# A change to a kernel

A Trainium2 kernel in Tile for eight cores. Each change is traced through the code before it is run; then its result is given, and at the end why.

## The inputs

From the reference program:

~~~python
D_MODEL = 1024
BATCH = 1
SEQ = 512
DEPTH = 2
CHUNK = 64
N_META = 16
WINDOW = 128
WINDOW_CHUNKS = WINDOW // CHUNK
HEAD_DIM = 64
ATTN_WIDTH = D_MODEL // 2
N_Q_HEADS = ATTN_WIDTH // HEAD_DIM
N_KV_HEADS = max(1, N_Q_HEADS // 4)
GQA_GROUP = N_Q_HEADS // N_KV_HEADS
KV_WIDTH = N_KV_HEADS * HEAD_DIM
ROPE_THETA = 10000.0
POOL_WIDTH = D_MODEL - ATTN_WIDTH
POOL_SIZES = (2, 4, 8, 16)
N_POOL_GROUPS = len(POOL_SIZES)
POOL_GROUP = POOL_WIDTH // N_POOL_GROUPS
IN_WIDTH = ATTN_WIDTH + 2 * KV_WIDTH + POOL_WIDTH
MIX_WIDTH = ATTN_WIDTH + POOL_WIDTH
D_FF = ((8 * D_MODEL // 3 + 127) // 128) * 128
CONV_WIDTH = 3
EPS = 1e-6
NEG_INF = -1e30
kernel_name = "hymba_swa_sink_pool_convffn"
_drawn_inputs = setup_float32
def setup_float32(seed: int = 0) -> dict:
    key = jax.random.key(0)
    ks = jax.random.split(key, 17)
    def nrm(k, shape, scale):
        return scale * jax.random.normal(k, shape, jnp.float32)
    return {
        "x": nrm(ks[0], (BATCH, SEQ, D_MODEL), 1.0),
        "meta_tokens": nrm(ks[1], (N_META, D_MODEL), 1.0),
        "attn_norm_g": 1.0 + nrm(ks[2], (DEPTH, D_MODEL), 0.02),
        "w_in": nrm(ks[3], (DEPTH, D_MODEL, IN_WIDTH), D_MODEL ** -0.5),
        "q_norm_g": 1.0 + nrm(ks[4], (DEPTH, HEAD_DIM), 0.02),
        "k_norm_g": 1.0 + nrm(ks[5], (DEPTH, HEAD_DIM), 0.02),
        "sinks": nrm(ks[6], (DEPTH, N_Q_HEADS), 0.5),
        "w_pool": nrm(ks[7], (DEPTH, N_POOL_GROUPS, POOL_GROUP, POOL_GROUP), POOL_GROUP ** -0.5),
        "pool_scale": 1.0 + nrm(ks[8], (DEPTH, POOL_WIDTH), 0.02),
        "w_out": nrm(ks[9], (DEPTH, MIX_WIDTH, D_MODEL), MIX_WIDTH ** -0.5),
        "ffn_norm_g": 1.0 + nrm(ks[10], (DEPTH, D_MODEL), 0.02),
        "w_gate": nrm(ks[11], (DEPTH, D_MODEL, D_FF), D_MODEL ** -0.5),
        "w_up": nrm(ks[12], (DEPTH, D_MODEL, D_FF), D_MODEL ** -0.5),
        "conv_w": nrm(ks[13], (DEPTH, CONV_WIDTH, D_FF), CONV_WIDTH ** -0.5),
        "conv_b": nrm(ks[14], (DEPTH, D_FF), 0.01),
        "w_down": nrm(ks[15], (DEPTH, D_FF, D_MODEL), D_FF ** -0.5),
    }
def setup_float32(seed=0):
    import zlib
    import numpy as np
    out = dict(_drawn_inputs(seed))
    spreads = {}
    factors = {'attn_norm_g': 3.397,
     'q_norm_g': 8.0,
     'k_norm_g': 8.0,
     'sinks': 8.0,
     'pool_scale': 3.806,
     'ffn_norm_g': 2.938,
     'conv_b': 8.0}
    for name, (base, spread) in spreads.items():
        noise = np.random.default_rng([zlib.crc32(name.encode()), seed]).standard_normal(out[name].shape)
        drawn = base * np.exp(spread * noise) if base else spread * noise
        out[name] = __import__('jax').numpy.asarray(drawn.astype(out[name].dtype))
    for name, factor in factors.items():
        out[name] = (out[name] * factor).astype(out[name].dtype)
    return out
def setup_inputs():
    return {k: jnp.asarray(v).astype(jnp.bfloat16) for k, v in setup_float32(0).items()}
~~~

## The kernel

This version passes the check below. Parts that the changes do not touch are left out, as marked.

~~~python
import numpy as np
import ml_dtypes
from concourse import mybir
import concourse.bass as bass
from concourse.replica_groups import PhysicalAddress, get_dma_mask_from_physical, logical_to_physical_core_id
F32 = mybir.dt.float32
BF = mybir.dt.bfloat16
ACT = mybir.ActivationFunctionType
ALU = mybir.AluOpType
AX = mybir.AxisListType
G8 = [list(range(8))]
CORES = ("core_a", "core_b", "hbm")
DEPTH, D, T, OWN, META, HID = 2, 1024, 80, 64, 16, 352
EPS = 1e-6
POOLS = (2, 4, 8, 16)
HT = (128, 128, 96)
def input_shard_spec():
    return {
        "x": (None, CORES, None),
        "w_gate": (None, None, CORES),
        "w_up": (None, None, CORES),
        "w_down": (None, CORES, None),
        "conv_w": (None, None, CORES),
        "conv_b": (None, CORES),
    }
# ... lines 26 to 31 left out
    mask = np.zeros((8, 1, 145), np.float32)
# ... lines 33 to 64 left out
    return sel.astype(bf), rope, amat.astype(bf), ahalo.astype(bf), mask.astype(bf), perm, blk.astype(bf), np.eye(128, dtype=np.float32)
def kernel(tc, ins, outs):
    nc = tc.nc
    out = outs[0]
    sel_t, rope_t, a_t, ah_t, mask_t, perm_t, blk_t, eye_t = [nc.inline_tensor(a, name=f"tab{i}") for i, a in enumerate(_tables())]
    eyeb_t = nc.inline_tensor(np.eye(128).astype(ml_dtypes.bfloat16), name="tabeyeb")
    import contextlib
    with contextlib.ExitStack() as es:
        cst = es.enter_context(tc.sbuf_pool(name="cst", bufs=1))
        wts = es.enter_context(tc.sbuf_pool(name="wts", bufs=1))
        wk = es.enter_context(tc.sbuf_pool(name="wk", bufs=2))
        wk1 = es.enter_context(tc.sbuf_pool(name="wk1", bufs=1))
        psp = es.enter_context(tc.psum_pool(name="psp", bufs=1))
        def ps(shape, dt=F32, *, bank):
            n = 1
            for s in shape[1:]:
                n *= s
            full = psp.tile([128, 512], F32, name=f"ps{bank}")
            ap = full[:] if dt == F32 else full[:].bitcast(dt)
            ap = ap[0:shape[0], 0:n]
            if len(shape) == 3:
                ap = ap.rearrange("p (a b) -> p a b", b=shape[2])
            elif len(shape) == 4:
                ap = ap.rearrange("p (a b c) -> p a b c", b=shape[2], c=shape[3])
            return ap
        mm = nc.tensor.matmul
        V, S, P = nc.vector, nc.scalar, nc.gpsimd
        ET = mybir.EngineType
        es.enter_context(tc.manual_schedule(engines={ET.PE, ET.Activation, ET.DVE, ET.SP}))
        SYNC = mybir.DependencyInfo(mybir.DependencyClass.Sync, mybir.DependencyReason.DATA)
        def after(dma, gate):
            tc.add_manual_dep(dma.ins, gate.ins.name, SYNC, reason="load order")
        def bc(ap, shape):
            return ap.to_broadcast(shape)
        xt = cst.tile([T, D], BF, name="xt")
        eyeb = cst.tile([128, 128], BF, name="eyeb")
        stg = cst.tile([4, 128], BF, name="stg")
        sks = cst.tile([2, 8], BF, name="sks")
        sta = cst.tile([16, 128], BF, name="sta")
        stb = cst.tile([48, 128], BF, name="stb")
        V.memset(stb[:], 0.0)
        nc.sync.dma_start(out=xt[0:64, :], in_=ins["x"][0])
        nc.sync.dma_start(out=xt[64:80, :], in_=ins["meta_tokens"][:, :])
        S.dma_start(out=eyeb[:], in_=eyeb_t[:, :])
        S.dma_start(out=sta[:], in_=ins["attn_norm_g"].rearrange("l (k p) -> (l k) p", p=128))
        S.dma_start(out=stg[2:4, 0:64], in_=ins["k_norm_g"][:, :])
        S.dma_start(out=stg[0:2, 0:64], in_=ins["q_norm_g"][:, :])
        S.dma_start(out=sks[:, 0:8], in_=ins["sinks"][:, :])
        pidP = nc.gpsimd.partition_id()
        W = []
        for l in range(DEPTH):
            W.append(dict(
                win=wts.tile([128, 8, 768], BF, name=f"win{l}"),
                wq=wts.tile([128, 8, 4, 2, 64], BF, name=f"wq{l}"),
                wout=wts.tile([128, 8, D], BF, name=f"wout{l}"),
                wpool=wts.tile([128, 4, 128], BF, name=f"wpool{l}"),
                wg=wts.tile([128, 8, 384], BF, name=f"wg{l}"),
                wu=wts.tile([128, 8, HID], BF, name=f"wu{l}"),
                wd=wts.tile([128, 3, D], BF, name=f"wd{l}"),
            ))
        rope = cst.tile([128, 2, T], F32, name="rope")
        amat = cst.tile([T, 4, T], BF, name="amat")
        ahal = cst.tile([16, 4, T], BF, name="ahal")
        mrow = cst.tile([1, 145], BF, name="mrow")
        perm = cst.tile([128, 128], F32, name="perm")
        blk = cst.tile([128, 128], BF, name="blk")
        eye = cst.tile([128, 128], F32, name="eye")
        sel = cst.tile([8, 5, 128], BF, name="sel")
        def ld_kv(l, ks):
            src = ins["w_in"][l].rearrange("(k p) c -> p k c", p=128)
            return nc.sync.dma_start(out=W[l]["win"][:, ks, 0:256], in_=src[:, ks, 512:768])
        def ld_u(l, ks):
            src = ins["w_in"][l].rearrange("(k p) c -> p k c", p=128)
            return nc.sync.dma_start(out=W[l]["win"][:, ks, 256:768], in_=src[:, ks, 768:1280])
        QT = []
        def ld_q(l, ks):
            src = ins["w_in"][l].rearrange("(k p) c -> p k c", p=128)
            i = len(QT)
            qt = wk1.tile([128, 4, 512], BF, name=f"qt{i}", tag=("xall0", "xall1", "ys0", "ys1")[i])
            QT.append(qt)
            return nc.sync.dma_start(out=qt[:], in_=src[:, ks, 0:512])
        def cp_q(l, half, eng):
            ks = slice(4 * half, 4 * half + 4)
            for a in range(2):
                dst = W[l]["wq"][:, ks, :, a, :]
                src = QT[2 * l + half][:, :, 256 * a:256 * a + 256].rearrange("p k (s d) -> p k s d", d=64)
                if eng is S:
                    S.activation(dst, src, ACT.Copy)
                else:
                    eng.tensor_copy(dst, src)
        def ld_wpool(l):
            return nc.sync.dma_start(out=W[l]["wpool"][:], in_=ins["w_pool"][l].rearrange("g c d -> c g d"))
        def ld_wout_hi(l):
            wo = ins["w_out"][l]
            return [nc.sync.dma_start(out=W[l]["wout"][:, k:k + 2, :], in_=wo[128 * k:128 * k + 256, :].rearrange("(k p) c -> p k c", p=128))
                    for k in (4, 6)]
        def ld_wout_lo(l, aa=(0, 1)):
            wo = ins["w_out"][l]
            return [nc.sync.dma_start(out=W[l]["wout"][64 * a:64 * a + 64, 0:4, :],
                                      in_=wo[256 * a:256 * a + 256, :].rearrange("(s d) c -> d s c", d=64)) for a in aa]
        def ld_gu(l):
            return [nc.sync.dma_start(out=W[l][n][:, :, 0:HID], in_=ins[s][l].rearrange("(k p) c -> p k c", p=128))
                    for n, s in (("wg", "w_gate"), ("wu", "w_up"))]
        def ld_d(l):
            return [nc.sync.dma_start(out=W[l]["wd"][:, 0:2, :], in_=ins["w_down"][l, 0:256, :].rearrange("(k p) c -> p k c", p=128)),
                    nc.sync.dma_start(out=W[l]["wd"][0:96, 2, :], in_=ins["w_down"][l, 256:352, :])]
        K0, K1 = slice(0, 4), slice(4, 8)
        S.preload_act_table_set("natural_log_exp_and_others")
# ... lines 173 to 177 left out
        P.dma_start(out=rope[:], in_=rope_t[bass.ds(pidP, 1)].rearrange("o p a t -> (o p) a t"))
        P.dma_start(out=perm[:], in_=perm_t[:, :])
        P.dma_start(out=blk[:], in_=blk_t[:, :])
        P.dma_start(out=mrow[:], in_=mask_t[bass.ds(pidP, 1)].rearrange("o p t -> (o p) t"))
        P.dma_start(out=sel[:], in_=sel_t[:, :, :])
        P.dma_start(out=amat[:], in_=a_t[bass.ds(pidP, 1)].rearrange("o p a t -> (o p) a t"))
        P.dma_start(out=ahal[:], in_=ah_t[bass.ds(pidP, 1)].rearrange("o p a t -> (o p) a t"))
        P.dma_start(out=stb[16:24, :], in_=ins["pool_scale"].rearrange("l (k p) -> (l k) p", p=128))
        P.dma_start(out=stb[0:16, :], in_=ins["ffn_norm_g"].rearrange("l (k p) -> (l k) p", p=128))
        for b in range(3):
            P.dma_start(out=stb[24 + 6 * b:30 + 6 * b, 0:HT[b]],
                        in_=ins["conv_w"].rearrange("l i h -> (l i) h")[:, 128 * b:128 * b + HT[b]])
            P.dma_start(out=stb[42 + 2 * b:44 + 2 * b, 0:HT[b]], in_=ins["conv_b"][:, 128 * b:128 * b + HT[b]])
        ones = cst.tile([128, 128], BF, name="ones")
        V.memset(ones[:], 1.0)
        onesd = cst.tile([128, 128], BF, name="onesd")
        V.memset(onesd[:], 1.0 / 128)
        pmx = cst.tile([128, T + 1], BF, name="pmx")
        V.memset(pmx[:], 0.0)
        gat = cst.tile([128, 3, 18], BF, name="gat")
        gat2 = cst.tile([128, 530], BF, name="gat2")
        V.memset(gat[:, :, 0:2], 0.0)
        wz = cst.tile([128, 512], BF, name="wz")
        V.memset(wz[:], 0.0)
        pidV = nc.vector.partition_id()
        kall = cst.tile([128, 9, 64], F32, name="kall")
        vall = cst.tile([64, 9, 128], BF, name="vall")
        uall = cst.tile([16, 9, 512], BF, name="uall")
# ... lines 206 to 208 left out
        def spin(n, bank):
            wp = ps([128, 512], bank=bank)
            for i in range(n):
                mm(wp, lhsT=wz[:, 0:128], rhs=wz[:], start=(i == 0), stop=(i == n - 1))
        spin(5, 0)
        h = wk.tile([128, 8, T], F32, name="h")
        xps = []
        for half in range(2):
            xp = ps([128, 4, T], BF, bank=1 + half)
            for k in range(4):
                kk = half * 4 + k
                nc.tensor.transpose(xp[:, k, :], xt[:, kk * 128:kk * 128 + 128], eyeb[0:T, 0:T])
            xps.append(xp)
        sap = ps([128, 16], BF, bank=3)
        nc.tensor.transpose(sap, sta[:], eyeb[0:16, 0:16])
        spin(4, 4)
        vec = cst.tile([128, 16], F32, name="vec")
        vgs = cst.tile([128, 6], F32, name="vgs")
        V.tensor_copy(vec[:], sap)
        V.tensor_copy(h[:, 0:4, :], xps[0])
        S.activation(h[:, 4:8, :], xps[1], ACT.Copy)
        qg = cst.tile([128, 2], F32, name="qg")
        snt = cst.tile([8, 2], BF, name="snt")
        vecb = cst.tile([128, 48], F32, name="vecb")
        def late_stg():
            V.tensor_copy(stg[:, 64:128], stg[:, 0:64])
            stp = ps([128, 6], BF, bank=6)
            nc.tensor.transpose(stp[:, 0:4], stg[:], eyeb[0:4, 0:4])
            nc.tensor.transpose(stp[0:8, 4:6], sks[:], eyeb[0:2, 0:2])
            V.tensor_copy(vgs[:, 0:4], stp[:, 0:4])
            V.tensor_copy(snt[:], stp[0:8, 4:6])
            V.tensor_scalar(qg[:], vgs[:, 0:2], 0.125, None, op0=ALU.mult)
        def late_vecb():
            sbp = ps([128, 48], BF, bank=2)
            nc.tensor.transpose(sbp, stb[:], eyeb[0:48, 0:48])
            V.tensor_copy(vecb[:], sbp)
        def norm_in(h, l, a, b, hg, hi, lo, sq, part):
            ks = slice(a, b)
            if part == 0:
                V.tensor_tensor(hg[:, ks, :], h[:, ks, :], bc(vec[:, 8 * l + a:8 * l + b].unsqueeze(2), [128, b - a, T]), ALU.mult)
                r = S.activation(hi[:, ks, :], hg[:, ks, :], ACT.Copy)
                S.activation(sq[:, ks, :], h[:, ks, :], ACT.Square)
                return r
            else:
                V.tensor_tensor(lo[:, ks, :], hg[:, ks, :], hi[:, ks, :], ALU.subtract)
        def rms_tiles():
            return (wk1.tile([128, 8, T], F32, name="hg"), wk1.tile([128, 8, T], BF, name="hi"),
                    wk1.tile([128, 8, T], BF, name="lo"), wk1.tile([128, 8, T], BF, name="sq"))
        hg, hi, lo, sq = rms_tiles()
        norm_in(h, 0, 0, 4, hg, hi, lo, sq, 0)
        hii = norm_in(h, 0, 4, 8, hg, hi, lo, sq, 0)
        norm_in(h, 0, 0, 4, hg, hi, lo, sq, 1)
        norm_in(h, 0, 4, 8, hg, hi, lo, sq, 1)
        cp_q(0, 0, V)
        d = ld_u(0, K0)
        after(d, hii)
        ld_u(0, K1)
        ld_wpool(0)
        def sinks_and_mask(l):
            sc = [ps([128, 2, 145], bank=6), ps([128, 307], bank=7)]
            sm = sc[1][:, 290:307]
            sc[1] = sc[1][:, 0:290].rearrange("p (a b) -> p a b", b=145)
            for a in range(2):
                for pr in range(2):
                    mm(sc[a][:, pr, 80:145], lhsT=ones[0:1, :], rhs=mrow[:, 80:145], start=(pr == 0), stop=False, skip_group_check=True)
                    mm(sc[a][:, pr, 144:145], lhsT=sel[:, 2 * a + pr, :], rhs=snt[:, l:l + 1], start=False, stop=True, skip_group_check=True)
            mm(sm[:, 16:17], lhsT=sel[:, 4, :], rhs=snt[:, l:l + 1], start=False, stop=True, skip_group_check=True)
            return sc, sm
        for l in range(DEPTH):
            w = W[l]
# ... lines 279 to 281 left out
            ms = ps([128, T], bank=1)
            def kmm(src, k, first, end):
                mm(kp, lhsT=w["win"][:, k, 0:128], rhs=src[:, k, :], start=first, stop=end)
            def qmm(src, k, first, end, ss=range(4)):
                for s in ss:
                    mm(qp[s // 2][:, s % 2, :], lhsT=w["wq"][:, k, s].rearrange("p a d -> p (a d)"), rhs=src[:, k, :],
                       start=(first and s % 2 == 0), stop=end, skip_group_check=True)
            vp = ps([T, 128], bank=4)
            up = ps([T, 512], bank=5)
            def vmm(k):
                mm(vp, lhsT=hi[:, k, :], rhs=w["win"][:, k, 128:256], start=(k == 0), stop=(k == 7))
            def umm(k):
                mm(up, lhsT=hi[:, k, :], rhs=w["win"][:, k, 256:768], start=(k == 0), stop=(k == 7))
            et = wk1.tile([128, T], BF, name="et")
            ks_ = wk1.tile([128, T], F32, name="ks")
            sqk = wk1.tile([128, T], BF, name="sqk")
            for k in range(4):
                kmm(hi, k, k == 0, False)
            if l == 0:
                for k in range(4):
                    kmm(lo, k, False, False)
            else:
                for k in range(4):
                    qmm(hi, k, k == 0, False)
# ... lines 306 to 311 left out
                    kmm(lo, k, False, False)
            for k in range(4, 8):
                kmm(lo, k, False, k == 7)
            for k in range(8):
                mm(ms, lhsT=ones[:], rhs=sq[:, k, :], start=(k == 0), stop=(k == 7))
            if l == 0:
                late_stg()
                for k in range(4):
                    qmm(hi, k, k == 0, False)
            S.activation(ks_[:], kp, ACT.Copy, scale=vgs[:, 2 + l:3 + l])
            S.activation(sqk[:], kp, ACT.Square)
            V.tensor_scalar(et[:], ms, EPS / D, EPS * EPS, op0=ALU.mult, op1=ALU.add)
            if l == 1:
                for k in range(4):
# ... lines 326 to 338 left out
            if l == 1:
                for k in range(4, 8):
                    vmm(k)
            else:
                for k in range(4):
                    qmm(lo, k, False, False)
            fk = wk1.tile([128, T], F32, name="fk")
            S.activation(fk[:], msk, ACT.Ln)
            S.activation(fk[:], fk[:], ACT.Exp, scale=-0.5)
            rt = wk1.tile([T, 1], F32, name="rt")
            S.activation(rt[:], mst, ACT.Ln, scale=1.0 / EPS)
            S.activation(rt[:], rt[:], ACT.Exp, scale=-0.5)
            t1k = wk1.tile([128, T], F32, name="t1k")
            t2k = wk1.tile([128, T], F32, name="t2k")
            kf = wk1.tile([128, 144], F32, name="kf")
            V.tensor_tensor(t1k[:], ks_[:], rope[:, 0, :], ALU.mult)
            if l == 0:
                cp_q(0, 1, V)
            V.tensor_tensor(t2k[:], rok, rope[:, 1, :], ALU.mult)
            V.tensor_tensor(t1k[:], t1k[:], t2k[:], ALU.add)
            kfi = V.tensor_tensor(kf[:, 0:80], t1k[:], fk[:], ALU.mult)
            if l == 0:
                for k in range(8):
# ... lines 362 to 367 left out
            qs = wk1.tile([128, 4, T], F32, name="qs")
            sqq = wk1.tile([128, 4, T], BF, name="sqq")
            t1 = wk1.tile([128, 4, T], F32, name="t1")
            t2 = wk1.tile([128, 4, T], F32, name="t2")
            fq = wk1.tile([128, 4, T], F32, name="fq")
            CP = (slice(0, 2), slice(2, 4))
# ... lines 374 to 394 left out
            us = wk1.tile([T, 512], BF, name="us")
            qf = wk1.tile([128, 4, 64], F32, name="qf")
            qm = wk1.tile([128, 4, META], F32, name="qm")
            vs = wk1.tile([T, 128], BF, name="vs")
# ... lines 399 to 405 left out
            with tc.collective(replica_groups=G8, shared_outs=[kall[:], vall[:], uall[:]], sems=3) as cc:
                ik = cc.remote_dma_broadcast_einops(kall[:, 1:9, :], kf[:, 0:64], remote_sem=cc.sems[2], repeat="R p f -> S p R f")
                cc.wait_inc(cc.sems[2], ik, acquire=[kall[:]])
                V.tensor_copy(kf[:, 80:144], kall[:, bass.ds(pidV, 1), :].squeeze(1))
                V.tensor_tensor(qm[:], t1[:, :, 64:80], fq[:, :, 64:80], ALU.mult)
                V.tensor_scalar(vs[:], vp, rt[:], None, op0=ALU.mult)
                iv = cc.remote_dma_broadcast_einops(vall[:, 1:9, :], vs[0:64, :], remote_sem=cc.sems[0], repeat="R p f -> S p R f")
                iu = cc.remote_dma_broadcast_einops(uall[:, 1:9, :], us[48:64, :], remote_sem=cc.sems[1], repeat="R p f -> S p R f")
                cc.wait_inc(cc.sems[0], iv, acquire=[vall[:]])
                cc.wait_inc(cc.sems[1], iu, acquire=[uall[:]])
            if l == 0:
                d = ld_wout_hi(0)
# ... lines 418 to 425 left out
            vpr = wk1.tile([64, 128], BF, name="vpr")
# ... lines 427 to 430 left out
            negm = wk1.tile([128, 5], F32, name="negm")
            for a in range(2):
                A = slice(64 * a, 64 * a + 64)
# ... lines 434 to 436 left out
            for a in range(2):
                A = slice(64 * a, 64 * a + 64)
                mm(sm[A, 0:16], lhsT=qm[A].rearrange("p s t -> p (s t)"), rhs=kf[A, 64:80], start=False, stop=True, skip_group_check=True)
            pj = wk1.tile([128, 4, 145], BF, name="pj")
            den = wk1.tile([128, 5], F32, name="den")
# ... lines 442 to 453 left out
            pds = wk1.tile([128, 4, T], BF, name="pds")
            mix = wk1.tile([128, 8, T], BF, name="mix")
            pt = [None, None]
            pt2 = [None, None]
            pts = wk1.tile([T, 5, 128], BF, name="pts")
            pts2 = wk1.tile([64, 4, 128], BF, name="pts2")
            pmn = wk1.tile([128, T], BF, name="pmn")
            OP = ((0, 4), (4, 6), (6, 8))
            def outp(hf, ks):
                a, b = OP[hf]
                for k in ks:
                    for m in range(a, b):
                        mm(ops[hf][:, m - a, :], lhsT=w["wout"][:, k, 128 * m:128 * m + 128], rhs=mix[:, k, :],
                           start=(k == 4 and m == a), stop=(k == 3), skip_group_check=True)
            def pv(a):
                A = slice(64 * a, 64 * a + 64)
                mm(opa[a][A, :, 0:64], lhsT=vs[:, A], rhs=pts[:, 2 * a:2 * a + 2, :], start=True, stop=False)
                mm(opa[a][A, :, 0:64], lhsT=vpr[:, A], rhs=pts2[:, 2 * a:2 * a + 2, :], start=False, stop=True)
            def nrm(j):
                a, i = j // 2, j % 2
                V.tensor_scalar(pj[:, j, 0:144], pj[:, j, 0:144], rcp[:, j:j + 1], None, op0=ALU.mult)
                if i == 0:
                    pt[a] = ps([T, 2 + a, 128], BF, bank=(1, 4)[a])
                    pt2[a] = ps([64, 2, 128], BF, bank=(2, 0)[a])
                nc.tensor.transpose(pt[a][:, i, :], pj[:, j, 0:80], eyeb[:])
                nc.tensor.transpose(pt2[a][:, i, :], pj[:, j, 80:144], eyeb[:])
            def pcopy(a):
                if a == 0:
                    S.activation(pts[:, 0:2, :], pt[a], ACT.Copy)
                else:
                    V.tensor_copy(pts[:, 2:5, :], pt[a])
                S.activation(pts2[:, 2 * a:2 * a + 2, :], pt2[a], ACT.Copy)
            rcp = wk1.tile([128, 5], F32, name="rcp")
            def rec(j):
                V.reciprocal(rcp[:, j:j + 1], den[:, j:j + 1])
# ... lines 489 to 511 left out
            for c in range(2):
                A = slice(64 * c, 64 * c + 64)
                mm(opa[c][A, :, 64:80], lhsT=vs[:, A], rhs=pts[:, 4, A], start=True, stop=True)
            V.tensor_copy(mix[0:64, 0:4, :], opa[0][0:64])
            S.activation(mix[64:128, 0:4, :], opa[1][64:128], ACT.Copy)
            outp(1, (4, 5, 6, 7))
            outp(2, (4, 5, 6, 7))
            h2 = wk1.tile([128, 8, T], F32, name="h2")
            for hf in range(3):
                outp(hf, (0, 1, 2, 3))
            sq2 = wk1.tile([128, 8, T], BF, name="sq2", tag="sq")
            hg2 = wk1.tile([128, 8, T], F32, name="hg2", tag="hg")
            ms2 = ps([128, T], bank=3)
            for hf, (a, b) in enumerate(OP):
                ks = slice(a, b)
                V.tensor_tensor(h2[:, ks, :], h[:, ks, :], ops[hf], ALU.add)
                S.activation(sq2[:, ks, :], h2[:, ks, :], ACT.Square)
                for k in range(a, b):
                    mm(ms2, lhsT=ones[:], rhs=sq2[:, k, :], start=(k == 0), stop=(k == 7))
            for hf in range(2):
                ks = slice(4 * hf, 4 * hf + 4)
                V.tensor_tensor(hg2[:, ks, :], h2[:, ks, :],
                                bc(vecb[:, 8 * l + 4 * hf:8 * l + 4 * hf + 4].unsqueeze(2), [128, 4, T]), ALU.mult)
            h = h2
            spin(6, 5)
            r2 = wk1.tile([128, T], F32, name="r2")
            S.activation(r2[:], ms2, ACT.Ln, bias=EPS, scale=1.0 / D)
            S.activation(r2[:], r2[:], ACT.Exp, scale=-0.5)
            S.preload_act_table_set("gelu_and_others")
            xh = [wk1.tile([128, 4, 64], BF, name=f"xh{i}") for i in range(2)]
            xm = wk1.tile([128, 8, META], BF, name="xm")
            xall = [wk1.tile([128, 8, 256], BF, name=f"xall{i}") for i in range(2)]
            for i in range(2):
                V.tensor_tensor(xh[i][:], hg2[:, 4 * i:4 * i + 4, 0:64], bc(r2[:, 0:64].unsqueeze(1), [128, 4, 64]), ALU.mult)
            xmi = V.tensor_tensor(xm[:], hg2[:, :, 64:80], bc(r2[:, 64:80].unsqueeze(1), [128, 8, META]), ALU.mult)
            with tc.collective(replica_groups=G8, shared_outs=[xall[0][:], xall[1][:]], sems=2) as cc:
                inc = [cc.remote_dma_broadcast_einops(xall[i][:], xh[i][:].rearrange("p k t -> p (k t)"), remote_sem=cc.sems[i],
                                                      repeat="R p f -> S p R f") for i in range(2)]
                for i in range(2):
                    cc.wait_inc(cc.sems[i], inc[i], acquire=[xall[i][:]])
            if not last:
                d = ld_d(0)
                after(d[0], xmi)
                ld_q(1, K0)
                ld_q(1, K1)
                ld_kv(1, K0)
                ld_kv(1, K1)
                ld_u(1, K0)
                ld_u(1, K1)
                ld_wpool(1)
                nc.sync.dma_start(out=eye[:], in_=eye_t[:, :])
            else:
                oall = [wts.tile([64, 8, 128 * n], BF, name=f"oall{i}", tag=("win0", "wg0", "wu0")[i]) for i, n in enumerate((4, 2, 2))]
                for o in oall:
                    P.memset(o[:].rearrange("p r f -> p (r f)").bitcast(F32), 0.0)
            PC = ((0, 4), (4, 6), (6, 8)) if last else ((0, 4), (4, 7), (7, 8))
            gps = [ps([128, 512], bank=i) for i in range(6)]
            def gmm(j, i):
                wt = w["wg"] if j < 3 else w["wu"]
                cs = slice(128 * (j % 3), 128 * (j % 3) + (64 if j == 5 else 128))
                xv = xall[i][:].rearrange("p r (k t) -> p k r t", k=4)
                for k in range(4):
                    first, end = i == 0 and k == 0, i == 1 and k == 3
                    if j == 5:
                        for c in range(2):
                            mm(gps[5][64 * c:64 * c + 64, 0:256], lhsT=wt[:, 4 * i + k, cs], rhs=xv[:, k, 4 * c:4 * c + 4], start=first, stop=end)
                    else:
                        mm(gps[j], lhsT=wt[:, 4 * i + k, cs], rhs=xv[:, k], start=first, stop=end)
            cw = lambda j, i: vecb[0:HT[j], 24 + 6 * j + 3 * l + i:25 + 6 * j + 3 * l + i]
            cb = lambda j: vecb[0:HT[j], 42 + 2 * j + l:43 + 2 * j + l]
            mps = ps([128, 6, META], bank=6)
            for j in range(3 if last else 6):
                wt = w["wg"] if j < 3 else w["wu"]
                n = HT[j % 3]
                cs = slice(128 * (j % 3), 128 * (j % 3) + n)
                for k in range(8):
                    mm(mps[0:n, j, :], lhsT=wt[:, k, cs], rhs=xm[:, k, :], start=(k == 0), stop=(k == 7))
            S.activation(gat[:, 0:2, 2:18], mps[:, 0:2, :], ACT.Copy)
            S.activation(gat[0:96, 2, 2:18], mps[0:96, 2, :], ACT.Copy)
            S.activation(gat2[0:96, 16:18], mps[0:96, 2, 14:16], ACT.Copy)
            S.activation(w["wg"][:, :, 352:384], w["wu"][:, :, 320:352], ACT.Copy)
            b2 = wk1.tile([128, 2, 2], F32, name="b2")
            for j in range(2):
                V.tensor_scalar(b2[:, j, :], gat[:, j, 16:18], cw(j, 0), None, op0=ALU.mult)
                V.scalar_tensor_tensor(b2[:, j, 0:1], gat[:, j, 17:18], cw(j, 1), b2[:, j, 0:1], op0=ALU.mult, op1=ALU.add)
            dg = wk1.tile([128, 3, 128], BF, name="dg")
            for j in (2,):
                n = HT[j]
                for i in range(3):
                    V.tensor_scalar(dg[0:n, i, 0:n], eyeb[0:n, 0:n], cw(j, i), None, op0=ALU.mult)
            hid = wk1.tile([128, 3, 528], BF, name="hid")
            if not last:
                cm = wk1.tile([128, 3, META], F32, name="cm")
                gm = wk1.tile([128, 3, META], F32, name="gm")
                for j in range(3):
                    n = HT[j]
                    V.tensor_scalar(cm[0:n, j, :], gat[0:n, j, 0:16], cw(j, 0), cb(j), op0=ALU.mult, op1=ALU.add)
                    V.scalar_tensor_tensor(cm[0:n, j, :], gat[0:n, j, 1:17], cw(j, 1), cm[0:n, j, :], op0=ALU.mult, op1=ALU.add)
                    V.scalar_tensor_tensor(cm[0:n, j, :], gat[0:n, j, 2:18], cw(j, 2), cm[0:n, j, :], op0=ALU.mult, op1=ALU.add)
                S.activation(gm[:, 0:2, :], cm[:, 0:2, :], ACT.Gelu)
                S.activation(gm[0:96, 2, :], cm[0:96, 2, :], ACT.Gelu)
                V.tensor_tensor(hid[:, 0:2, 0:16], gm[:, 0:2, :], mps[:, 3:5, :], ALU.mult)
                V.tensor_tensor(hid[0:96, 2, 0:16], gm[0:96, 2, :], mps[0:96, 5, :], ALU.mult)
                cp_q(1, 0, V)
                cp_q(1, 1, V)
            for j in range(6):
                gmm(j, 0)
                if j == 3 and not last:
                    ym = wk1.tile([128, 8, META], BF, name="ym")
                    ymr = wk1.tile([128, 8, 128], BF, name="ymr")
                    ymp = ps([128, 8, META], bank=7)
                    for m in range(8):
                        for jj in range(3):
                            n = HT[jj]
                            mm(ymp[:, m, :], lhsT=w["wd"][0:n, jj, 128 * m:128 * m + 128], rhs=hid[0:n, jj, 0:16], start=(jj == 0), stop=(jj == 2))
                    S.activation(ym[:], ymp, ACT.Copy)
                    with tc.collective(replica_groups=G8, shared_outs=[ymr[:]], sems=1) as cc:
                        im = cc.remote_dma_broadcast_einops(ymr[:], ym[:].rearrange("p m t -> p (m t)"), remote_sem=cc.sems[0], repeat="R p f -> S p R f")
                        cc.wait_inc(cc.sems[0], im, acquire=[ymr[:]])
            for j in range(3):
                gmm(j, 1)
            ge = [None] * 3
            c1 = [wk1.tile([128, 512], F32, name=f"c1{j}") for j in range(2)]
            cps = ps([128, 512], bank=6)
            def evac(j):
                if j < 2:
                    S.activation(c1[j][:], gps[j], ACT.Copy, scale=cw(j, 2))
                else:
                    return S.activation(gat2[0:96, 18:530], gps[2][0:96, :], ACT.Copy)
            def gelu(j):
                n = HT[j]
                ge[j] = wk.tile([128, 512], BF, name="ge")
                src = c1[j][0:n, :] if j < 2 else cps[0:n, :]
                S.activation(ge[j][0:n, :], src, ACT.Gelu, bias=cb(j))
            def pconv(j):
                n = HT[j]
                for i in range(3):
                    mm(cps[0:n, :], lhsT=dg[0:n, i, 0:n], rhs=gat2[0:n, 16 + i:528 + i], start=(i == 0), stop=(i == 2))
            def vconv(j):
                V.scalar_tensor_tensor(c1[j][:, 1:512], gps[j][:, 0:511], cw(j, 1), c1[j][:, 1:512], op0=ALU.mult, op1=ALU.add)
                V.scalar_tensor_tensor(c1[j][:, 2:512], gps[j][:, 0:510], cw(j, 0), c1[j][:, 2:512], op0=ALU.mult, op1=ALU.add)
                V.tensor_tensor(c1[j][:, 0:2], c1[j][:, 0:2], b2[:, j, :], ALU.add)
            def hmul(j, part=0):
                if j < 2:
                    V.tensor_tensor(hid[:, j, 16:528], ge[j][:], gps[3 + j], ALU.mult)
                elif part == 0:
                    V.tensor_tensor(hid[64:96, 2, 16:528], ge[2][64:96, :], gps[2][96:128, :], ALU.mult)
                else:
                    for c in range(2):
                        V.tensor_tensor(hid[0:64, 2, 16 + 256 * c:272 + 256 * c], ge[2][0:64, 256 * c:256 * c + 256],
                                        gps[5][64 * c:64 * c + 64, 0:256], ALU.mult)
            evac(0)
            evac(1)
            g2i = evac(2)
            if not last:
                d = ld_wout_hi(1)
                after(d[0], g2i)
                ld_wout_lo(1, (0,))
            vconv(0)
            gmm(3, 1)
# ... lines 672 to 683 left out
            if not last:
                h3 = wk.tile([128, 8, T], F32, name="h")
                ysm = wk1.tile([128, 128], F32, name="ysm")
            ys = [wk1.tile([128, 8, b - a, 64], BF, name=f"ys{i}" if i == 0 else f"ys{i}_{l}", tag=f"ys{i}") for i, (a, b) in enumerate(PC)]
            yr = [wk1.tile([128, 8, 64 * (b - a)], BF, name=f"yr{i}_{l}", tag=f"yr{i}") for i, (a, b) in enumerate(PC)]
            yps = {}
            def dmm(m, js):
                if m not in yps:
                    yps[m] = ps([128, 512], bank=(0, 1, 7, 2, 3, 4, 5)[m])
                for j in js:
                    n = HT[j]
                    mm(yps[m], lhsT=w["wd"][0:n, j, 128 * m:128 * m + 128], rhs=hid[0:n, j, 16:528], start=(j == 0), stop=(j == 2))
            def yev(m):
                i = [q for q, (a, b) in enumerate(PC) if a <= m < b][0]
                dst = ys[i][:, :, m - PC[i][0], :]
                src = yps[m].rearrange("p (s t) -> p s t", t=64)
                if m == 7:
                    S.activation(dst[:, 0:4], src[:, 0:4], ACT.Copy)
                    V.tensor_copy(dst[:, 4:8], src[:, 4:8])
                elif m % 2 == 0:
                    S.activation(dst, src, ACT.Copy)
                else:
                    V.tensor_copy(dst, src)
            for m in range(4):
                dmm(m, (0,))
# ... lines 709 to 716 left out
            for c in range(2):
# ... lines 718 to 722 left out
                if c == 0:
                    S.activation(dst, y7.rearrange("p (s t) -> p s t", t=64), ACT.Copy)
                else:
                    V.tensor_copy(dst, y7.rearrange("p (s t) -> p s t", t=64))
            so = [y[:] for y in yr]
            with tc.collective(replica_groups=G8, shared_outs=so, sems=len(so)) as cc:
                inc = []
                def rs_send(i):
                    inc.append(cc.remote_dma_broadcast_einops(yr[i][:], ys[i][:].rearrange("p s m t -> p s (m t)"), remote_sem=cc.sems[i],
                                                              rearrange="R p S f -> S p R f"))
                def rs_wait(i):
                    cc.wait_inc(cc.sems[i], inc[i], acquire=[yr[i][:]])
                rs_send(0)
                rs_send(1)
# ... lines 737 to 740 left out
            if not last:
                hg, hi, lo, sq = rms_tiles()
                def hsum(i):
                    a, b = PC[i]
                    sump = ps([128, b - a, 64], bank=(5, 4, 1)[i])
                    for r in range(8):
                        mm(sump, lhsT=eyeb[:], rhs=yr[i][:, r, :].rearrange("p (m t) -> p m t", t=64), start=(r == 0), stop=(r == 7))
                    V.tensor_tensor(h3[:, a:b, 0:64], h[:, a:b, 0:64], sump, ALU.add)
                def hnorm(i, part):
                    return norm_in(h3, 1, PC[i][0], PC[i][1], hg, hi, lo, sq, part)
                V.tensor_reduce(ysm[:], ymr[:].rearrange("p r f -> p f r"), AX.X, ALU.add)
                V.tensor_tensor(h3[:, :, 64:80], h[:, :, 64:80], ysm[:].rearrange("p (m t) -> p m t", t=META), ALU.add)
                sc, sm = sinks_and_mask(1)
                hsum(0)
# ... lines 755 to 765 left out
            else:
                fin = []
                fm = []
                def fsum(i):
                    a, b = PC[i]
                    sump = ps([128, b - a, 64], bank=1 + i)
                    for r in range(8):
                        mm(sump, lhsT=eyeb[:], rhs=yr[i][:, r, :].rearrange("p (m t) -> p m t", t=64), start=(r == 0), stop=(r == 7))
                    fm.append(wk1.tile([128, b - a, 64], BF, name=f"fm{i}"))
                    V.tensor_tensor(fm[i][:], h[:, a:b, 0:64], sump, ALU.add)
                def ftr(i):
                    a, b = PC[i]
                    ft = ps([64, b - a, 128], BF, bank=4 + i)
                    for m in range(b - a):
                        nc.tensor.transpose(ft[:, m, :], fm[i][:, m, :], eyeb[:])
                    fin.append(wk1.tile([64, 128 * (b - a)], BF, name=f"fin{i}"))
                    S.activation(fin[i][:].rearrange("p (a b) -> p a b", b=128), ft, ACT.Copy)
                fsum(0)
                ftr(0)
                fsum(1)
                fsum(2)
                ftr(1)
                ftr(2)
                with tc.collective(replica_groups=G8, shared_outs=[o[:] for o in oall], sems=3) as cc:
                    for arm in tc.SwitchCoreId([ET.Pool], n=128):
                        rank = arm.logical % 8
                        phys = [logical_to_physical_core_id(arm.logical - rank + r, arm.node_id_4) for r in range(8)]
                        mask = [get_dma_mask_from_physical(p, phys[0]) for p in phys]
                        root = PhysicalAddress.from_phys(phys[0], node_id=arm.node_id_4)
                        for i in range(3):
                            cc.remote_dma(oall[i][:, rank, :], fin[i][:], remote_sem=cc.sems[i], pid=root.pnc, routing_id=root.rid,
                                          dma_engine_mask=mask[rank])
                        if rank == 0:
                            for i in range(3):
                                cc.wait_inc(cc.sems[i], sum(m.bit_count() for m in mask), acquire=[oall[i][:]])
                for q, (a, b) in enumerate(PC):
                    nc.sync.dma_start(out=out[0][:, 128 * a:128 * b].rearrange("(r p) f -> p r f", p=64), in_=oall[q][:])
~~~

## The check

Each version is built for the chip and then run in the instruction-level simulator with its race detector on. The run must end, and the outputs must be finite and agree with the reference within bounds. A version can fail by a data race, a semaphore race, a deadlock, NaN or inf, wrong values, a read of memory that it has not written, or a refusal by the build. The simulator fills memory that was never written with NaN and refuses most reads of bytes that still belong to an earlier tile. Tile gives a tile its slot at its first write; tiles of one tag take their slots in the order in which the code first writes them, while other ready work may be reordered; a deadlock over slots is found when the kernel is built.

## Change 1, to the kernel above

~~~diff
--- before.py
+++ after.py
@@ -148,10 +148,10 @@
             for a in range(2):
                 dst = W[l]["wq"][:, ks, :, a, :]
                 src = QT[2 * l + half][:, :, 256 * a:256 * a + 256].rearrange("p k (s d) -> p k s d", d=64)
-                if eng is S:
+                if eng is S or eng is None and a == 1:
                     S.activation(dst, src, ACT.Copy)
                 else:
-                    eng.tensor_copy(dst, src)
+                    V.tensor_copy(dst, src)
         def ld_wpool(l):
             return nc.sync.dma_start(out=W[l]["wpool"][:], in_=ins["w_pool"][l].rearrange("g c d -> c g d"))
         def ld_wout_hi(l):
@@ -230,11 +230,13 @@
         qg = cst.tile([128, 2], F32, name="qg")
         snt = cst.tile([8, 2], BF, name="snt")
         vecb = cst.tile([128, 48], F32, name="vecb")
-        def late_stg():
+        def late_stg0():
             V.tensor_copy(stg[:, 64:128], stg[:, 0:64])
             stp = ps([128, 6], BF, bank=6)
             nc.tensor.transpose(stp[:, 0:4], stg[:], eyeb[0:4, 0:4])
             nc.tensor.transpose(stp[0:8, 4:6], sks[:], eyeb[0:2, 0:2])
+            return stp
+        def late_stg1(stp):
             V.tensor_copy(vgs[:, 0:4], stp[:, 0:4])
             V.tensor_copy(snt[:], stp[0:8, 4:6])
             V.tensor_scalar(qg[:], vgs[:, 0:2], 0.125, None, op0=ALU.mult)
@@ -257,9 +259,11 @@
         hg, hi, lo, sq = rms_tiles()
         norm_in(h, 0, 0, 4, hg, hi, lo, sq, 0)
         hii = norm_in(h, 0, 4, 8, hg, hi, lo, sq, 0)
+        stp = late_stg0()
         norm_in(h, 0, 0, 4, hg, hi, lo, sq, 1)
+        late_stg1(stp)
         norm_in(h, 0, 4, 8, hg, hi, lo, sq, 1)
-        cp_q(0, 0, V)
+        cp_q(0, 0, None)
         d = ld_u(0, K0)
         after(d, hii)
         ld_u(0, K1)
@@ -315,7 +319,6 @@
             for k in range(8):
                 mm(ms, lhsT=ones[:], rhs=sq[:, k, :], start=(k == 0), stop=(k == 7))
             if l == 0:
-                late_stg()
                 for k in range(4):
                     qmm(hi, k, k == 0, False)
             S.activation(ks_[:], kp, ACT.Copy, scale=vgs[:, 2 + l:3 + l])
@@ -594,11 +597,6 @@
             for j in range(2):
                 V.tensor_scalar(b2[:, j, :], gat[:, j, 16:18], cw(j, 0), None, op0=ALU.mult)
                 V.scalar_tensor_tensor(b2[:, j, 0:1], gat[:, j, 17:18], cw(j, 1), b2[:, j, 0:1], op0=ALU.mult, op1=ALU.add)
-            dg = wk1.tile([128, 3, 128], BF, name="dg")
-            for j in (2,):
-                n = HT[j]
-                for i in range(3):
-                    V.tensor_scalar(dg[0:n, i, 0:n], eyeb[0:n, 0:n], cw(j, i), None, op0=ALU.mult)
             hid = wk1.tile([128, 3, 528], BF, name="hid")
             if not last:
                 cm = wk1.tile([128, 3, META], F32, name="cm")
@@ -628,25 +626,30 @@
                     with tc.collective(replica_groups=G8, shared_outs=[ymr[:]], sems=1) as cc:
                         im = cc.remote_dma_broadcast_einops(ymr[:], ym[:].rearrange("p m t -> p (m t)"), remote_sem=cc.sems[0], repeat="R p f -> S p R f")
                         cc.wait_inc(cc.sems[0], im, acquire=[ymr[:]])
-            for j in range(3):
+            for j in (0, 2, 1):
                 gmm(j, 1)
             ge = [None] * 3
             c1 = [wk1.tile([128, 512], F32, name=f"c1{j}") for j in range(2)]
-            cps = ps([128, 512], bank=6)
+            c2 = wk1.tile([128, 512], F32, name="c2", tag="hg")
+            c2t = wk1.tile([128, 512], F32, name="c2t", tag="h2")
             def evac(j):
                 if j < 2:
                     S.activation(c1[j][:], gps[j], ACT.Copy, scale=cw(j, 2))
                 else:
-                    return S.activation(gat2[0:96, 18:530], gps[2][0:96, :], ACT.Copy)
+                    r = S.activation(gat2[0:96, 18:530], gps[2][0:96, :], ACT.Copy)
+                    S.activation(c2[0:96, :], gps[2][0:96, :], ACT.Copy, scale=cw(2, 2))
+                    return r
             def gelu(j):
                 n = HT[j]
                 ge[j] = wk.tile([128, 512], BF, name="ge")
-                src = c1[j][0:n, :] if j < 2 else cps[0:n, :]
+                src = c1[j][0:n, :] if j < 2 else c2[0:n, :]
                 S.activation(ge[j][0:n, :], src, ACT.Gelu, bias=cb(j))
             def pconv(j):
                 n = HT[j]
-                for i in range(3):
-                    mm(cps[0:n, :], lhsT=dg[0:n, i, 0:n], rhs=gat2[0:n, 16 + i:528 + i], start=(i == 0), stop=(i == 2))
+                P.tensor_scalar(c2t[0:n, :], gat2[0:n, 17:529], cw(j, 1), None, op0=ALU.mult)
+                P.tensor_tensor(c2[0:n, :], c2[0:n, :], c2t[0:n, :], ALU.add)
+                P.tensor_scalar(c2t[0:n, :], gat2[0:n, 16:528], cw(j, 0), None, op0=ALU.mult)
+                P.tensor_tensor(c2[0:n, :], c2[0:n, :], c2t[0:n, :], ALU.add)
             def vconv(j):
                 V.scalar_tensor_tensor(c1[j][:, 1:512], gps[j][:, 0:511], cw(j, 1), c1[j][:, 1:512], op0=ALU.mult, op1=ALU.add)
                 V.scalar_tensor_tensor(c1[j][:, 2:512], gps[j][:, 0:510], cw(j, 0), c1[j][:, 2:512], op0=ALU.mult, op1=ALU.add)
@@ -661,8 +664,8 @@
                         V.tensor_tensor(hid[0:64, 2, 16 + 256 * c:272 + 256 * c], ge[2][0:64, 256 * c:256 * c + 256],
                                         gps[5][64 * c:64 * c + 64, 0:256], ALU.mult)
             evac(0)
+            g2i = evac(2)
             evac(1)
-            g2i = evac(2)
             if not last:
                 d = ld_wout_hi(1)
                 after(d[0], g2i)
@@ -787,16 +790,18 @@
                 ftr(1)
                 ftr(2)
                 with tc.collective(replica_groups=G8, shared_outs=[o[:] for o in oall], sems=3) as cc:
-                    for arm in tc.SwitchCoreId([ET.Pool], n=128):
-                        rank = arm.logical % 8
-                        phys = [logical_to_physical_core_id(arm.logical - rank + r, arm.node_id_4) for r in range(8)]
-                        mask = [get_dma_mask_from_physical(p, phys[0]) for p in phys]
-                        root = PhysicalAddress.from_phys(phys[0], node_id=arm.node_id_4)
-                        for i in range(3):
-                            cc.remote_dma(oall[i][:, rank, :], fin[i][:], remote_sem=cc.sems[i], pid=root.pnc, routing_id=root.rid,
-                                          dma_engine_mask=mask[rank])
-                        if rank == 0:
-                            for i in range(3):
-                                cc.wait_inc(cc.sems[i], sum(m.bit_count() for m in mask), acquire=[oall[i][:]])
-                for q, (a, b) in enumerate(PC):
-                    nc.sync.dma_start(out=out[0][:, 128 * a:128 * b].rearrange("(r p) f -> p r f", p=64), in_=oall[q][:])
+                    for pieces in ((0,), (1, 2)):
+                        for arm in tc.SwitchCoreId([ET.Pool], n=128):
+                            rank = arm.logical % 8
+                            phys = [logical_to_physical_core_id(arm.logical - rank + r, arm.node_id_4) for r in range(8)]
+                            mask = [get_dma_mask_from_physical(p, phys[0]) for p in phys]
+                            root = PhysicalAddress.from_phys(phys[0], node_id=arm.node_id_4)
+                            for i in pieces:
+                                cc.remote_dma(oall[i][:, rank, :], fin[i][:], remote_sem=cc.sems[i], pid=root.pnc, routing_id=root.rid,
+                                              dma_engine_mask=mask[rank])
+                            if rank == 0:
+                                for i in pieces:
+                                    cc.wait_inc(cc.sems[i], sum(m.bit_count() for m in mask), acquire=[oall[i][:]])
+                        for q in pieces:
+                            a, b = PC[q]
+                            nc.sync.dma_start(out=out[0][:, 128 * a:128 * b].rearrange("(r p) f -> p r f", p=64), in_=oall[q][:])
~~~

### Trace

1. The diff, hunk by hunk.
- `cp_q`: a `None` engine sends a=0 to DVE and a=1 to ACT. It touches `wq` and `QT`.
- `late_stg` becomes `late_stg0` (copy into `stg`, two transposes into bank 6) and `late_stg1` (`vgs`, `snt`, `qg`).
- The calls move up among the `norm_in` calls; `cp_q(0, 0, None)`; the old call is dropped.
- `dg` and its three DVE writes are removed.
- `gmm(j, 1)` order becomes 0, 2, 1. `cps` (bank 6) is removed. `c2` [128,512] F32 takes tag `hg`, and `c2t` [128,512] F32 takes tag `h2`.
- `evac(2)` also writes `c2[0:96]`; `gelu(2)` reads `c2`; `pconv` becomes four Pool operations.
- `evac(2)` moves ahead of `evac(1)`.
- The final gather splits into pieces (0,) and (1, 2), with the output DMAs inside the collective.

2. `cp_q`. The only printed calls are with `V` and `None`. For `None`, a=0 falls to `V.tensor_copy` and a=1 to `S.activation(..., Copy)`. The destinations are `wq[:, 0:4, :, 0, :]` and `wq[:, 0:4, :, 1, :]`, disjoint SBUF bytes, with source halves 0:256 and 256:512 of a tile written by `ld_q`. Both halves are still written before `qmm` reads k=0..3. This closes.

3. `late_stg0` and `late_stg1`. Are the inputs there? `stg[2:4, 0:64]` and `stg[0:2, 0:64]` come from two ACT DMAs, and columns 64:128 from the DVE copy; `sks` and `eyeb` are loaded earlier too. `stp` takes bank 6, written by the two transposes and read by the two DVE copies in `late_stg1`. The transposes write columns 0:4 on all partitions and 4:6 on rows 0:8, exactly what is read. `vgs[:, 0:4]` is then read by `ks_` at column 2+l, after the new position. `sinks_and_mask` reads `snt`; its layer-0 call is not printed, but `snt` is written earlier than before. The move is harmless on the printed lines.

4. `dg` removal. Its only printed reader was the old `pconv`, which is replaced. The old `cps` bank 6 user disappears, and `mps` keeps bank 6 with no successor from `cps`. No unwritten read follows.

5. `gmm` order and `evac`. Trips are j=0, 2, 1, each finishing accumulation of its own bank with i=1, k=3. `evac(0)` reads bank 0, `evac(2)` bank 2, `evac(1)` bank 1; each matches a bank whose stop matmul is issued ahead in code. The extra `evac(2)` copy reads bank 2 rows 0:96 with scale `cw(2, 2)`, shape [96,1] F32, and writes `c2[0:96]`. It is on ACT, which may read PSUM. This closes.

6. New Pool operations. Their operands are `c2`, `c2t`, `gat2` and a `vecb` column: all SBUF, so the rule that GpSimd cannot reach PSUM is respected. Columns 17:529 and 16:528 are 512 wide; `gat2[0:96, 16:18]` is written from `mps` and 18:530 by `evac(2)`, so every byte read is written. Taps agree: output t uses 18+t scaled by `cw(2,2)`, 17+t by `cw(2,1)` and 16+t by `cw(2,0)`. Arithmetic is right. The Pool sequence reuses `c2t` as write, read, write, read on the same 96 partitions, and Tile tracks the hazards.

7. `c2` with tag `hg`. `wk1` has `bufs=1`, and a tile's name is its tag unless one is given: the code itself relies on this by giving `hg2` `tag="hg"` to share with `name="hg"`. The order of first writes in layer 0 is `hg`, `hg2`, `c2`, then the next `hg` from `rms_tiles()`. The last readers of `hg2` are the `xh` and `xm` multiplies, which precede the gate matmuls. So `c2`'s first write, in `evac(2)`, can get the slot. `c2` needs 2048 bytes against 8·80·4 = 2560 already reserved. The next `hg` waits for `gelu(2)`, which comes earlier. This one closes.

8. `c2t` with tag `h2`. The same rule puts it in the single slot of `h2 = wk1.tile([128, 8, T], F32, name="h2")`. Is `h2` dead when `pconv` first writes `c2t`? The line `h = h2` keeps the tile as the residual. Later printed reads in layer 0 are `V.tensor_tensor(h3[:, a:b, 0:64], h[:, a:b, 0:64], sump, ALU.add)` in `hsum` and `V.tensor_tensor(h3[:, :, 64:80], h[:, :, 64:80], ...)`. In layer 1, `fsum` reads `h[:, a:b, 0:64]`. Layer 0's `h3` is first written by these adds, so it is no copy of `h2` made beforehand. `h2` is therefore live across `pconv`.

9. What must happen for `h2` to be released? All its readers must finish, `hsum` included. `hsum` sums `yr`, which arrives through `rs_send` of `ys`. `ys` is evacuated from `yps`, and `dmm` accumulates over j=0..2 with `stop=(j == 2)`, reading `hid[0:96, 2, 16:528]`. That region is written by `hmul(2)` from `ge[2]`, which `gelu(2)` computes from `c2`.

10. And `c2`? `pconv`'s second line, `P.tensor_tensor(c2[0:n, :], c2[0:n, :], c2t[0:n, :], ALU.add)`, needs the first write of `c2t`, which needs the slot of `h2`. The loop is closed: `c2t` waits for `h2`'s release, `h2` for `hsum`, `hsum` for `yr`, `yr` for `hid`, `hid` for `gelu(2)`, and `gelu(2)` for `pconv`. Could an unseen line break it? The calls of `pconv` and `gelu(2)` lie in 672 to 683, left out; for correct taps `pconv` must precede `gelu(2)`. Even the other order would leave DVE and ACT work for `hsum` behind no release of the slot before `pconv` in code order. With one slot there is no second place for `c2t`, and reordering Pool work cannot help a dependency cycle.

11. Does the failure instead show as overwritten data? Slots are granted only after release, so `c2t` never lands on live `h2` bytes; the allocator waits instead. The symptom is a slot deadlock found at build, ahead of any simulated race or wrong value.

12. Final gather. Piece 0 fires one switch and rank 0 waits on `cc.sems[0]`; then pieces 1 and 2 use sems 1 and 2. Each semaphore has one sum and one wait, so no increments are shared. Each output DMA reads `oall[q]`, cleared by the Pool memset and acquired on rank 0 in the arm. How the builder treats output DMAs inside the collective the Trainium skill does not say; nothing printed shows a fault.

13. Weighing. The slot cycle of steps 8 to 10 occurs in layer 0 on every schedule and is met at build, before the gather could matter. The forecast is a deadlock over the `h2` slot.

Verdict before the run: it deadlocks (chance of passing: 4 in 100).

### Result

The version deadlocked.

~~~text
concourse.bass_interp.DeadlockException: Deadlock detected!
Tile c2t_817 (needed by I-832, InstTensorScalarPtr from kernel.py::649) is waiting for a slot of tag 'h2' of pool 'wk1' (bufs=1); all of that tag's slots are held by h2_569.
Tile ps2_877 (needed by I-878, InstMatmult from kernel.py::698) is waiting for a slot of tag 'ps2' (without tag= or offset=, a tile's tag is its name) of pool 'psp' (bufs=1); all of that tag's slots are held by ps2_660.
If the tiles on a line above must be live at the same time, raise bufs= for their tag or give some of them another tag.
Core 0, ins I-833, InstTensorTensor from kernel.py::650 deadlocked waiting for instruction I-832, InstTensorScalarPtr from kernel.py::649 to complete in instruction I-833
Core 0, ins I-834, InstTensorScalarPtr from kernel.py::651 deadlocked waiting for instruction I-832, InstTensorScalarPtr from kernel.py::649 to complete in instruction I-834
Core 0, ins I-834, InstTensorScalarPtr from kernel.py::651 deadlocked waiting for instruction I-833, InstTensorTensor from kernel.py::650 to complete in instruction I-834
Core 0, ins I-835, InstTensorTensor from kernel.py::652 deadlocked waiting for instruction I-834, InstTensorScalarPtr from kernel.py::651 to complete in instruction I-835
Core 0, ins I-835, InstTensorTensor from kernel.py::652 deadlocked waiting for instruction I-833, InstTensorTensor from kernel.py::650 to complete in instruction I-835
Core 0, ins I-849, InstActivation from kernel.py::646 deadlocked waiting for instruction I-835, InstTensorTensor from kernel.py::652 to complete in instruction I-849
Core 0, ins I-858, InstLoadActFuncSet from kernel.py::683 deadlocked waiting for instruction I-849, InstActivation from kernel.py::646 to start in instruction I-858
Core 0, ins I-860, InstTensorTensor from kernel.py::661 deadlocked waiting for instruction I-849, InstActivation from kernel.py::646 to complete in instruction I-860
[cut]
~~~

## Trying a fix

Steps 8 to 10 found it: `c2t_817`, first written by I-832, waits for the single `h2` slot of `wk1`, held by `h2_569`. The `ps2_877` wait follows from the same stall. `c2t` needs a dead 2048-byte slot; `xt`'s fits without growth.

~~~diff
--- before.py
+++ after.py
@@ -632,5 +632,5 @@
             c1 = [wk1.tile([128, 512], F32, name=f"c1{j}") for j in range(2)]
             c2 = wk1.tile([128, 512], F32, name="c2", tag="hg")
-            c2t = wk1.tile([128, 512], F32, name="c2t", tag="h2")
+            c2t = cst.tile([128, 512], F32, name="c2t", tag="xt")
             def evac(j):
                 if j < 2:
~~~

The printed readers of `xt` are the opening transposes into `xps`, so its slot is free long before `pconv`, and `h2` stays live for `hsum`. 512 F32 elements need 2048 bytes, exactly what `xt` reserves, so the SBUF total does not grow. What remains is a left-out late reader of `xt`, likely absent, and a fault hidden by the deadlock, chiefly in the split gather. Its waits and output reads look sound. Chance of passing: 86 in 100.

The patched version passed the check.

The run confirms that a dead slot outside tag `h2` cures the fault, and that no deadlock, race or wrong value was hidden behind it, though the patched version was not run on a chip. The change is kept whole apart from the slot of `c2t`. That no left-out line reads `xt` late was a guess, which the pass bears out. No hunk was tested alone.

## Why change 1 failed

The rule that decides the case is in the message: with `bufs=1`, a tile waits until the holder of its tag is released. The code makes that wait circular, because the holder's last read needs the result of the waiting tile. Before the change no printed tile shared the tag `h2`, and `pconv` accumulated in PSUM through `cps`, so it needed no SBUF scratch tile for its sums.

On a chip. The build stops while the instructions are being ordered, so no program exists and nothing reaches a chip.

The trace in hindsight. The forecast was right. Step 8 decided it by finding `h2` live across `pconv`, and steps 9 and 10 closed the circle. Step 10 has one remark that the printed code does not support: "Even the other order would leave DVE and ACT work for `hsum` behind no release of the slot". With `gelu(2)` first, `hid` would not depend on `pconv`, so the traced circle would be broken; that order was not run. Step 10 rested on left-out lines for the order of the calls, and the result settles this: the Gelu waits for the last line of `pconv`. Step 7's sharing of `hg` and step 12's split gather are unchanged in the patched version, which passed, so the check accepts them. Step 12 is wrong that rank 0 waits in its arm: `cc.wait_inc` only declares that the semaphore will gain a count and holds no engine, and the output DMA, which reads the acquired `oall[q]` after the arms join, is what waits for the largest count that an arm announced.

To carry over. When a scratch tile takes the tag of another tile in a `bufs=1` pool, follow every later name of that tile (here `h = h2`) to its last read. If that tile is written first and any of its reads needs the scratch tile's result, the tag's one slot can never come free.
